# A change to a kernel

A Trainium2 kernel in raw Bass. Each change is traced through the code before it is run; then its result is given, and at the end why.

## The inputs

From the reference program:

~~~python
D_MODEL = 1024
BATCH = 1
SEQ = 128
DEPTH = 2
DEC_BATCH = 1
DEC_SEQ = 256
PAST_LEN = 128
GRID_W = 64
N_EVEN = (DEPTH + 1) // 2
N_ODD = DEPTH // 2
LRU_WIDTH = D_MODEL // 2
LRU_HEADS = 8
LRU_BLOCK = LRU_WIDTH // LRU_HEADS
LRU_C = 8.0
LRU_CONV = 4
SC_WIDTH = D_MODEL // 2
SC_CONV = 3
IN_WIDTH = 2 * LRU_WIDTH + 3 * SC_WIDTH
N_HEADS = 16
HEAD_DIM = D_MODEL // N_HEADS
WIN_R = 8
WIN_C = 16
Q_BLOCK = 128
D_FF = 2816
N_EXPERTS = 8
TOP_K = 2
EPS = 1e-6
NEG_INF = -1e30
kernel_name = "hybrid_diffusion_rglru_shortconv_natten_moe_step"
~~~

The reference program's inputs, by name, type and shape:

~~~text
x_prompt: float32 [1, 128, 1024]
x_sample: float32 [1, 256, 1024]
state_lru: float32 [1, 1, 2, 512]
cache_k: float32 [1, 1, 16, 128, 64]
cache_v: float32 [1, 1, 16, 128, 64]
c: float32 [1, 1024]
c_ctx: float32 [1024]
norm1_g: float32 [2, 1024]
norm2_g: float32 [2, 1024]
w_mod: float32 [2, 1024, 6144]
b_mod: float32 [2, 6144]
w_in: float32 [1, 1024, 2560]
lru_conv_w: float32 [1, 4, 512]
lru_conv_b: float32 [1, 512]
lru_wa: float32 [1, 2, 8, 64, 64]
lru_ba: float32 [1, 2, 512]
lru_wx: float32 [1, 2, 8, 64, 64]
lru_bx: float32 [1, 2, 512]
lru_lam: float32 [1, 2, 512]
sc_conv_w: float32 [1, 3, 512]
sc_conv_b: float32 [1, 512]
w_out: float32 [1, 1024, 1024]
ffn_w_gate: float32 [1, 1024, 2816]
ffn_w_up: float32 [1, 1024, 2816]
ffn_w_down: float32 [1, 2816, 1024]
w_qkv: float32 [1, 1024, 3072]
w_o: float32 [1, 1024, 1024]
rpb: float32 [1, 16, 15, 31]
w_router: float32 [1, 1024, 8]
moe_w_gate: float32 [1, 8, 1024, 2816]
moe_w_up: float32 [1, 8, 1024, 2816]
moe_w_down: float32 [1, 8, 2816, 1024]
final_g: float32 [1024]
~~~

## The kernel

This version passes the check below. Parts that the changes do not touch are left out, as marked.

~~~python
from contextlib import ExitStack
import numpy as np
import concourse.bass as bass
from concourse import mybir
F32 = mybir.dt.float32
F32R = mybir.dt.float32r
I32 = mybir.dt.int32
U32 = mybir.dt.uint32
ALU = mybir.AluOpType
ACT = mybir.ActivationFunctionType
AX_X = mybir.AxisListType.X
P = 128
D = 1024
KC = D // P
T_PROMPT, T_SAMPLE = 128, 256
TILES = (T_PROMPT + T_SAMPLE) // P
GRID_W = 64
HEADS, HD = 16, 64
WIN_C, RPB_R, RPB_C = 16, 15, 31
LRU_W = 512
LC = LRU_W // P
LRU_C = 8.0
D_FF = 2816
SF = 256
WIDTH = [SF] * (D_FF // SF - 1) + [SF // 2] * 2
START = [sum(WIDTH[:j]) for j in range(len(WIDTH))]
STEPS = len(WIDTH)
PIECES = 4
EXPERTS = 8
EPS = 1e-6
NEG = -1e30
GAP = 2
W = T_PROMPT + GAP + T_SAMPLE
S0 = T_PROMPT + GAP
TOK = [0, S0, S0 + P]
SLOT = 6144
SLOTS = 3
UNIT = 2048
SPLIT = 2 * 2 * KC * 2 * SF
COL = {}
def columns():
    at = 0
    for name, n in (("c", 8), ("c_ctx", 8), ("norm1", 16),
                    ("norm2", 16), ("conv_w", 16), ("conv_b", 4), ("ba", 8), ("bx", 8), ("lam", 8),
                    ("sc_w", 12), ("sc_b", 4), ("state", 8)):
        COL[name] = at
        at += n
    return at
N_COLS = columns()
assert N_COLS <= P
MODS = 6 * D
GROUP = 4 * 256
SHIFT_SCALE = 2 * KC
C_ID, C_BEFORE, C_ONES, C_MASK, C_NEG, C_IOTA = 0, 128, 256, 384, 448, 512
C_TOKEN, C_EXP, C_ROW = C_IOTA + 384, C_IOTA + 387, C_IOTA + 395
N_CONST = C_ROW + 8
WORK = 18560
# ... lines 58 to 74 left out
def hybrid_step(nc, consts, x_prompt, x_sample, state_lru, cache_k, cache_v, c, c_ctx, norm1_g, norm2_g,
# ... lines 76 to 80 left out
    with ctx:
        def sb(name, shape, dt=F32):
            return ctx.enter_context(nc.sbuf_tensor(name, shape, dt))
        def sem(name):
            return ctx.enter_context(nc.semaphore(name))
        hn_rows = nc.dram_tensor("hn_rows", (P * TILES, D), F32, kind="Internal").ap()
        mod_rows = nc.dram_tensor("mod_rows", (2, 2 * MODS), F32, kind="Internal").ap()
        y_rows = nc.dram_tensor("y_rows", (EXPERTS * P * TILES + P, D), F32, kind="Internal").ap()
        ring = sb("ring", [P, SLOTS, SLOT])
        mod_extra = sb("mod_extra", [P, UNIT])
        k_sb = sb("k_sb", [P, N_CONST])
        vec_rows = sb("vec_rows", [P, 2, P])
# ... lines 93 to 98 left out
        stats = sb("stats", [P, 8, 4])
# ... lines 100 to 102 left out
        with ExitStack() as first:
            work = first.enter_context(nc.sbuf_tensor("work", [P, WORK], F32))
            xn = first.enter_context(nc.sbuf_tensor("xn", [P, KC * W], F32))
            hn_t = first.enter_context(nc.sbuf_tensor("hn_t", [P, KC, W], F32))
# ... lines 107 to 111 left out
        def at(off, *dims):
            n = int(np.prod(dims))
            v = work[:, off:off + n]
            if len(dims) == 2:
                v = v.rearrange("p (a b) -> p a b", a=dims[0])
            if len(dims) == 3:
                v = v.rearrange("p (a b c) -> p a b c", a=dims[0], b=dims[1])
            return v
        ident = k_sb[:, C_ID:C_ID + P]
        before = k_sb[:, C_BEFORE:C_BEFORE + P]
        ones = k_sb[:, C_ONES:C_ONES + P]
        xn_tok = xn[:, 0:TILES * D].rearrange("p (t d) -> p t d", t=TILES)
        y_t = xn[:, :].rearrange("p (c w) -> p c w", c=KC)
        PW = W + 3
# ... lines 126 to 145 left out
        bias = at(0, HEADS * 6, GRID_W)
        o = HEADS * 6 * GRID_W
        q_t = at(o, KC, W)
        kk_t = at(o + KC * W, KC, W)
        v_tok = at(o + 2 * KC * W, TILES, D)
        o += 2 * KC * W + TILES * D
        kc_t = at(o, KC, P)
        vc = at(o + D, D)
        s_buf = mod_extra[:, 0:768].rearrange("p (a b) -> p a b", a=2)
        p_buf = mod_extra[:, 768:1536].rearrange("p (a b) -> p a b", a=2)
# ... lines 156 to 162 left out
        def step_buffers(off):
            return at(off, SF), at(off + SF, SF), at(off + 2 * SF, 2, P)
# ... lines 165 to 193 left out
        ps = ctx.enter_context(nc.psum_tensor("ps", [P, 8, 512], F32))
        s_const, s_x, s_vec, s_bd, s_cache, s_bias, s_router = (sem("ld_" + n) for n in
            ("const", "x", "vec", "bd", "cache", "bias", "router"))
# ... lines 197 to 207 left out
        mod_copied, mod_bias_in, mod_row_ok, mod_stored, mod_in = (sem("mod_" + n) for n in
            ("copied", "bias_in", "row_ok", "stored", "rows_in"))
        gains_ok = sem("gains_ok")
        ssq_ok, std_ok, xn_ok = sem("ssq_ok"), sem("std_ok"), sem("xn_ok")
        var_ok = sem("var_ok")
        nt_done = sem("norm_turned")
        hn_dve, hn_act = sem("hn_dve"), sem("hn_act")
# ... lines 215 to 222 left out
        out_ps, res_ok = sem("mix_product"), sem("residual_ok")
# ... lines 224 to 229 left out
        qk_ps, qk_ok, v_ps, v_ok = sem("qk_ps"), sem("qk_ok"), sem("v_ps"), sem("v_ok")
# ... lines 231 to 246 left out
        qk_dve, ctx_d, ot_d, ffn_ps = sem("qk_dve_ok"), sem("ctx_dve_ok"), sem("o_t_dve"), sem("ffn_ps")
# ... lines 248 to 250 left out
        F_IN, F_OUT, F_FFN = 0, 5, 7
        F_QKV = F_FFN + STEPS
        F_O = F_QKV + 6
        F_MOE = F_O + 2
        n_dma = [1] * F_FFN + [2] * STEPS + [1] * (F_MOE - F_QKV)
        def slot_of(n):
            return n % SLOTS
        def filled(n):
            return 16 * sum(n_dma[m] for m in range(n + 1) if m % SLOTS == n % SLOTS)
        def frees(n):
            return n == F_OUT or n == F_O
        def last_use(n):
            if frees(n):
                return ring_free[slot_of(n)], sum(frees(m) for m in range(n + 1) if m % SLOTS == n % SLOTS)
            if n < F_OUT:
                return pj, first_item["xcvbg"[n]] + 4
            if F_FFN <= n < F_QKV:
                return lo_ok, PIECES * (n - F_FFN + 1)
            if F_QKV <= n < F_QKV + 4:
                return qk_ps, 4 * (n - F_QKV + 1)
            if F_QKV + 4 <= n < F_O:
                return v_ps, 3 * (n - F_QKV - 3)
            return out_ps, TILES * {F_OUT + 1: 1, F_O + 1: 3}[n]
        TURNS = STEPS // SLOTS
        BASE_FULL = [16 * sum(n_dma[m] for m in range(F_MOE) if m % SLOTS == s) for s in range(SLOTS)]
        def mod_slot(s):
            return mod_extra[:, :] if s == 3 else ring[:, s, 2 * UNIT:3 * UNIT]
        def slab(n):
            return ring[:, slot_of(n), 0:4096].rearrange("p (k f) -> p k f", k=KC)
        def gate_up_raw(s, j):
            return ring[:, s, 0:4096].rearrange("p (g x) -> p g x", g=2)[:, :, 0:KC * WIDTH[j]]\
                .rearrange("p g (k f) -> p g k f", k=KC)
        def down_raw(s, j):
            return ring[:, s, 4096:4096 + WIDTH[j] // P * D].rearrange("p (f d) -> p f d", d=D)
        def split_piece(j, s, part, n):
            k = slice(n * KC // PIECES, (n + 1) * KC // PIECES)
            return (gate_up_raw(s, j)[:, :, k, :],
                    split[:, j % 2, part, k, 0:2 * WIDTH[j]].rearrange("p k (g f) -> p g k f", g=2))
        def cols_of(j):
            return slice(START[j], START[j] + WIDTH[j])
        kview = "(k p) f -> p k f"
        IN_ORDER = [0, 3, 4, 2, 1]
        QKV_ORDER = [2, 3, 0, 1, 4, 5]
        MOD_SPLIT = [(0, 2), (2, 4), (4, 6), (6, 8), (8, 10), (10, 12)]
        items = []
        for g, (kind, eng) in enumerate((("x", "d"), ("c", "a"), ("gate", "a"), ("v", "d"), ("b", "a"), ("g", "a"))):
            for m in range(16 if kind == "gate" else 4):
# ... lines 298 to 300 left out
        for kind, m, eng in items:
# ... lines 302 to 304 left out
        for n, (kind, m, eng) in enumerate(items):
            first_item.setdefault(kind, n)
        PB = 6
        units = [(t, h) for t in (1, 2, 0) for h in range(HEADS)]
        def reverse(v):
            return v.rearrange("p (t q) -> p t q", t=2)[:, :, ::-1]
        def by_tile(v):
            return v.rearrange("p (t q) -> p t q", t=2)
        block = ctx.enter_context(nc.Block())
        @block.sync
        def _(sp):
            def fill(n, dst, src):
                if n >= SLOTS:
                    sp.wait_ge(*last_use(n - SLOTS))
                sp.dma_start(dst, src).then_inc(ring_full[slot_of(n)], 16)
            def mod_group(src, g, first):
                for s in range(4):
                    if not first:
                        sp.wait_ge(mod_used, g * 4 + (s - 3))
                    sp.dma_start(mod_slot(s).rearrange("p (k f) -> p k f", k=KC),
                                 src(s)).then_inc(mod_full[s], 16)
            w0, w1 = (w_mod[l].rearrange(kview, p=P) for l in range(2))
            mod_group(lambda s: w0[:, :, s * 256:(s + 1) * 256], 0, True)
            mod_group(lambda s: w0[:, :, (4 + s) * 256:(5 + s) * 256], 1, False)
            win = w_in[0].rearrange(kview, p=P)
            for f in range(5):
                g = IN_ORDER[f]
                fill(F_IN + f, slab(F_IN + f), win[:, :, g * 512:(g + 1) * 512])
                lo, hi = MOD_SPLIT[f + 1]
                wl, off = (w0, 0) if hi <= 6 else (w1, 6)
                with sp.Fori(lo, hi) as g:
                    mod_group(lambda s: wl[:, :, bass.ds(((g - off) * 4 + s) * 256, 256)], g, False)
# ... lines 337 to 370 left out
            def gate_up_fill(e, j):
                s = slot_of(F_MOE + j)
                for g, wt in enumerate((wge, wue)):
                    sp.dma_start(gate_up_raw(s, j)[:, g], wt[:, bass.ds(e, 1), :, cols_of(j)]
                                 .rearrange("p e k f -> p (e k) f")).then_inc(ring_full[s], 16)
            def down_fill(e, j):
                s = slot_of(F_FFN + j)
                sp.dma_start(down_raw(s, j), wde[:, bass.ds(e, 1), START[j] // P:(START[j] + WIDTH[j]) // P]
                             .rearrange("p e f d -> p (e f) d")).then_inc(down_full[s], 16)
# ... lines 380 to 418 left out
            def ordered(ins):
                n_chain[0] += 1
                ins.then_inc(chain_p, 1)
                pool.wait_ge(chain_p, n_chain[0])
# ... lines 423 to 429 left out
            def load_mod_bias(g):
                pool.dma_start(mod_bias, bias_rows[g * GROUP:(g + 1) * GROUP].partition_broadcast(2))\
                    .then_inc(mod_bias_in, 16)
            def load_mod_rows(a, b, count):
                pool.wait_ge(mod_stored, 16 * count)
                for g in range(2):
                    pool.dma_start(vec_rows[0:b - a, g, :],
                                   mod_rows[g, a * P:b * P].rearrange("(r p) -> r p", p=P)).then_inc(mod_in, 16)
# ... lines 438 to 459 left out
            def gather(k, col):
                table = (idx_a, idx_b)[k]
                pool.tensor_copy(idx_now[:, k:k + 1], table[:, col]).then_inc(idx_ok[k], 1)
            def gather_rows(k):
                pool.indirect_dma_start(
                    out=xg[k], out_offset=None, in_=hn_rows,
                    in_offset=bass.IndirectOffsetOnAxis(ap=idx_now[:, k:k + 1], axis=0),
                ).then_inc(gathered[k], 16)
# ... lines 468 to 488 left out
        def _(act):
            n_chain = [0]
            def ordered(ins):
                n_chain[0] += 1
                ins.then_inc(chain_a, 1)
                act.wait_ge(chain_a, n_chain[0])
# ... lines 495 to 523 left out
            act.activation(cond[:, :, 1], cols[:, COL["c"]:COL["c"] + 8], ACT.Silu).then_inc(cond_ok, 1)
            def mod_out(*groups):
                for g in groups:
                    if g:
                        act.wait_ge(mod_stored, 16 * g)
                    for hf in range(2):
                        act.wait_ge(mod_used, 4 * g + 2 * hf + 2)
                        act.activation(mod_row[:, 512 * hf:512 * hf + 512], ps[0:2, 6 + hf, :],
                                       ACT.Copy).then_inc(mod_copied, 1)
            def squares(n):
                if n == 0:
                    act.wait_ge(s_x, 32)
                else:
                    act.wait_ge(res_ok, n * TILES)
                for t in range(TILES):
                    act.activation(xn_tok[:, t, :], x[:, t, :], ACT.Square,
                                   accum_out=stats[:, n, t:t + 1]).then_inc(ssq_ok, 1)
            def norm(n):
                if n:
                    squares(n)
                act.wait_ge(var_ok, n + 1)
                act.activation(stats[:, n, 0:3], stats[:, n, 0:3], ACT.Sqrt).then_inc(std_ok, 1)
                if n == 4:
                    return
                act.wait_ge(gains_ok, n + 1)
                base = (n // 2) * 48 + (n % 2) * 24
                for ci in range(KC):
                    if ci % 2:
                        act.wait_ge(nt_done, n * KC + ci + 1)
                        for g, (lo, hi, plo) in enumerate(((0, T_PROMPT, 0), (S0, W, P))):
                            ins = act.activation(hn_t[:, ci, lo:hi], ps[:, ci, plo:plo + hi - lo], ACT.Identity,
                                                 bias=modv[:, base + ci, g:g + 1], scale=gains[:, ci, g:g + 1])
                        ins.then_inc(hn_act, 1)
            def gate_in(n):
                at_ = (n // 2) * MODS + (3 * (n % 2) + 2) * D
                if n:
                    act.wait_ge(res_ok, n * TILES)
                else:
                    act.wait_ge(mod_stored, 16 * (2 * MODS // GROUP))
                for g in range(2):
                    act.dma_start(gate_b[:, g, :], mod_rows[g, at_:at_ + D].partition_broadcast(P)).then_inc(gb_ok, 16)
            act.sem_inc(mod_copied, 2)
            squares(0)
            mod_out(0, 1)
            norm(0)
            act.wait_ge(lam_e, 1)
            act.activation(lamz, lamz, ACT.Exp).then_inc(lam_e, 1)
            mods_before = {"c": (2, 3), "gate": (4, 5), "g": (8, 9)}
            for n, (kind, m, eng) in enumerate(items):
                if eng != "a":
                    continue
# ... lines 575 to 591 left out
                if kind == "gate" and m == 15:
                    act.wait_ge(lam_ok, 1)
                    for d in range(2):
                        if d:
                            act.wait_ge(mix_ok, 1)
                        act.wait_ge(ev_a, [v for (s, v), it in zip(ev_n, items) if it[:2] == ("gate", 15)][0])
                        for ch in range(LC):
                            act.activation(dec[:, ch, :], gr[d][:, ch, :], ACT.Exp,
# ... lines 600 to 603 left out
                        ins.then_inc(tanh_ok, 1)
                        act.wait_ge(m_ok, d + 1)
                        act.activation(gr[d], gr[d], ACT.Sqrt).then_inc(root_ok, 1)
                        mod_out(6 + d)
            mod_out(10, 11)
            gate_in(0)
            act.wait_ge(zero_ok, 1)
            busy = [y_rows[(e * TILES + 1) * P:(e + 1) * TILES * P, :] for e in range(EXPERTS)]
# ... lines 612 to 616 left out
            def split_high(j, s):
                for n in range(PIECES):
                    raw, high = split_piece(j, s, 0, n)
                    act.activation(high, raw, ACT.Copy).then_inc(hi_ok, 1)
            def split_high_ffn(j):
                n = F_FFN + j
                act.wait_ge(ring_full[slot_of(n)], filled(n))
                split_high(j, slot_of(n))
            act.wait_ge(y_ok, 1)
            act.wait_ge(st_t, 1)
            split_high_ffn(0)
            split_high_ffn(1)
            norm(1)
            act.wait_ge(nt_done, 2 * KC)
            act.wait_ge(hn_dve, 2 * 4)
            act.wait_ge(hn_act, 2 * 4)
            for t in range(TILES):
                act.activation(hn_hi[:, :, TOK[t]:TOK[t] + P], hn_t[:, :, TOK[t]:TOK[t] + P],
                               ACT.Copy).then_inc(hx_hi, 1)
            gate_in(1)
            def silu(k, j, count, buf):
                act.wait_ge(gu_ready[k], count + 1)
                act.activation(buf[0][:, 0:WIDTH[j]], ps[:, 0, 0:WIDTH[j]], ACT.Silu).then_inc(silu_ok[k], 1)
            for j in range(STEPS):
# ... lines 641 to 646 left out
            for n in range(16):
                if n % 2:
                    act.wait_ge(qk_ps, n + 1)
                    m = n % 8
                    if n < 8:
                        act.activation(kk_t[:, m, :], ps[:, n % 6, 0:W], ACT.Copy).then_inc(qk_ok, 1)
                    else:
                        act.activation(q_t[:, m, 0:P], ps[:, n % 6, 0:P], ACT.Copy, scale=HD ** -0.5)
                        act.activation(by_tile(q_t[:, m, S0:W]), reverse(ps[:, n % 6, S0:W]), ACT.Copy,
                                       scale=HD ** -0.5).then_inc(qk_ok, 1)
            for n in range(6):
                if n % 2:
                    act.wait_ge(v_ps, n + 1)
                    f, t = n // 3, n % 3
                    act.activation(v_tok[:, t, f * 512:(f + 1) * 512], ps[:, n, :], ACT.Copy).then_inc(v_ok, 1)
            act.wait_ge(v_ok, 3)
            act.wait_ge(v_dve_ok, 3)
            act.dma_start(new_v[0, 0].rearrange("h s d -> s h d"),
                          v_tok[:, 0, :].rearrange("p (h d) -> p h d", h=HEADS)).then_inc(st_kv, 16)
            act.wait_ge(kt_ok, 1)
            act.dma_start(new_k[0, 0].rearrange("h s d -> s h d"),
# ... lines 668 to 714 left out
            def turned_in(k, count):
                act.wait_ge(xg_turned[k], count)
                for hf in range(2):
                    ins = act.activation(xg_hi[k][:, 4 * hf:4 * hf + 4, :],
                                         ps[:, 6 + hf, :].rearrange("p (a b) -> p a b", a=4), ACT.Copy)
                ins.then_inc(xgt_a[k], 1)
# ... lines 721 to 731 left out
                def split_ahead(j, of_round):
                    s = slot_of(F_MOE + j)
                    act.wait_ge(ring_full[s], of_round * (32 * TURNS) + (BASE_FULL[s] + 32 * (j // SLOTS + 1)))
                    split_high(j, s)
# ... lines 736 to 777 left out
        def _(dve):
            n_chain = [0]
            def ordered(ins):
                n_chain[0] += 1
                ins.then_inc(chain_d, 1)
                dve.wait_ge(chain_d, n_chain[0])
            def col(name, n):
                return cols[:, COL[name] + n:COL[name] + n + 1]
            def mod_columns(a, b, bank):
                dve.wait_ge(vec_t, 2 if a == 0 else 3)
                dve.tensor_copy(modv[:, a:b, :],
                                ps[:, bank, 0:2 * P].rearrange("p (g m) -> p m g", g=2)[:, 0:b - a, :]).then_inc(mod_ok, 1)
            def set_gains(n):
                base = (n // 2) * 48 + (n % 2) * 24 + 8
                name = ("norm1", "norm2")[n % 2]
                g0 = COL[name] + 8 * (n // 2)
                if n:
                    dve.wait_ge(hn_act, 4 * n)
                dve.scalar_tensor_tensor(out=gains[:, :, :], in0=modv[:, base:base + 8, :], scalar=1.0,
                                         in1=cols[:, g0:g0 + 8].unsqueeze(2).to_broadcast([P, 8, 2]),
                                         op0=ALU.add, op1=ALU.mult).then_inc(gains_ok, 1)
            def norm(n):
                if n < 4:
                    set_gains(n)
                dve.wait_ge(ssq_ok, TILES * (n + 1))
                st = stats[:, n, 0:3]
                dve.tensor_scalar(st, st, 1.0 / D, EPS, ALU.mult, ALU.add).then_inc(var_ok, 1)
                dve.wait_ge(std_ok, n + 1)
                ordered(dve.reciprocal(st, st))
                if n == 4:
                    return
                for t in range(TILES):
                    dve.tensor_scalar(xn_tok[:, t, :], x[:, t, :], stats[:, n, t:t + 1], None, ALU.mult).then_inc(xn_ok, 1)
                base = (n // 2) * 48 + (n % 2) * 24
                dve.wait_ge(gains_ok, n + 1)
                for ci in range(0, KC, 2):
                    dve.wait_ge(nt_done, n * KC + ci + 1)
                    for g, (lo, hi, plo) in enumerate(((0, T_PROMPT, 0), (S0, W, P))):
                        ins = dve.tensor_scalar(hn_t[:, ci, lo:hi], ps[:, ci, plo:plo + hi - lo],
                                                gains[:, ci, g:g + 1], modv[:, base + ci, g:g + 1], ALU.mult, ALU.add)
                    ins.then_inc(hn_dve, 1)
            def residual(n, bank):
                dve.wait_ge(gb_ok, 32 * (n + 1))
                for t in range(TILES):
                    dve.wait_ge(out_ps, n * TILES + t + 1)
                    for hf in range(2):
                        lo, hi = hf * 512, hf * 512 + 512
                        b = ps[:, bank(t, hf), :]
                        dve.tensor_tensor(b, b, gate_b[:, min(t, 1), lo:hi], ALU.mult).then_inc(chain_d, 1)
                        n_chain[0] += 1
                    dve.wait_ge(chain_d, n_chain[0])
                    for hf in range(2):
                        lo, hi = hf * 512, hf * 512 + 512
                        ins = dve.tensor_tensor(x[:, t, lo:hi], x[:, t, lo:hi], ps[:, bank(t, hf), :], ALU.add)
                        if hf == 0:
                            n_chain[0] += 1
                            ins.then_inc(chain_d, 1)
                        else:
                            ins.then_inc(res_ok, 1)
            dve.wait_ge(vec_t, 1)
            dve.tensor_copy(cols[:, 0:N_COLS], ps[:, 0, 0:N_COLS]).then_inc(cols_ok, 1)
            dve.wait_ge(cols_ok, 1)
            lam = cols[:, COL["lam"]:COL["lam"] + 2 * LC]
            ordered(dve.scalar_tensor_tensor(out=lamz, in0=lam, scalar=-1.0, in1=lam, op0=ALU.mult, op1=ALU.min))
            dve.tensor_scalar(lamp, lam, -1.0, 0.0, ALU.mult, ALU.max).then_inc(lam_e, 1)
            mod_columns(0, SHIFT_SCALE, 6)
            dve.wait_ge(mod_ok, 1)
            dve.wait_ge(s_x, 32)
            norm(0)
            dve.wait_ge(lam_e, 2)
# ... lines 848 to 920 left out
            dve.tensor_copy(st_rows[0:8, :], ps[0:8, 7, 0:P]).then_inc(st_r, 1)
            def split_low(j, s, count, pieces):
                for n in pieces:
                    raw, high = split_piece(j, s, 0, n)
                    _, low = split_piece(j, s, 1, n)
                    dve.wait_ge(hi_ok, count + (n + 1))
                    dve.tensor_tensor(low, raw, high.bitcast(F32), ALU.subtract).then_inc(lo_ok, 1)
            def split_low_ffn(j, pieces):
                split_low(j, slot_of(F_FFN + j), PIECES * j, pieces)
            for j in range(2):
                split_low_ffn(j, range(PIECES))
            mod_columns(SHIFT_SCALE, 96, 6)
            residual(0, lambda t, hf: 3 * hf + t)
            dve.wait_ge(mod_ok, 2)
            norm(1)
            dve.wait_ge(nt_done, 2 * KC)
            for t in range(TILES):
                tok = slice(TOK[t], TOK[t] + P)
                dve.wait_ge(hx_hi, t + 1)
                dve.tensor_tensor(hn_lo[:, :, tok], hn_t[:, :, tok], hn_hi[:, :, tok].bitcast(F32),
                                  ALU.subtract).then_inc(hx_lo, 1)
            def hidden(k, j, count, buf):
                w = WIDTH[j]
                dve.wait_ge(silu_ok[k], count + 1)
                dve.tensor_tensor(buf[1][:, 0:w], buf[0][:, 0:w], ps[:, 0, w:2 * w], ALU.mult).then_inc(h_ok[k], 1)
            def hidden_turned(k, j, count, buf):
                w = WIDTH[j]
                dve.wait_ge(h_turned[k], count + 1)
                dve.tensor_copy(buf[2][:, 0:w // P, :], ps[:, 1, 0:w].rearrange("p (f t) -> p f t", t=P))\
                    .then_inc(ht_ok[k], 1)
# ... lines 951 to 956 left out
                    hidden_turned(k, j, j, ffn_buf)
                    if ahead:
                        split_low_ffn(j + 2, range(PIECES // 2, PIECES))
            residual(1, lambda t, hf: 2 + 2 * t + hf)
            norm(2)
            for n in range(0, 16, 2):
                dve.wait_ge(qk_ps, n + 1)
                m = n % 8
                if n < 8:
                    dve.tensor_copy(kk_t[:, m, :], ps[:, n % 6, 0:W]).then_inc(qk_dve, 1)
                else:
                    dve.tensor_scalar(q_t[:, m, 0:P], ps[:, n % 6, 0:P], HD ** -0.5, None, ALU.mult)
                    dve.tensor_scalar(by_tile(q_t[:, m, S0:W]), reverse(ps[:, n % 6, S0:W]), HD ** -0.5, None,
                                      ALU.mult).then_inc(qk_dve, 1)
            dve.wait_ge(kt_ps, 1)
            dve.tensor_copy(k_out, ps[:, 6:8, :].rearrange("p a b -> p (a b)")).then_inc(kt_ok, 1)
            for n in range(0, 6, 2):
                dve.wait_ge(v_ps, n + 1)
                f, t = n // 3, n % 3
                dve.tensor_copy(v_tok[:, t, f * 512:(f + 1) * 512], ps[:, n, :]).then_inc(v_dve_ok, 1)
            dve.wait_ge(ctx_t, 1)
            dve.tensor_copy(kc_t[:, 0:4, :], ps[:, 6, :].rearrange("p (a b) -> p a b", a=4)).then_inc(ctx_d, 1)
            dve.wait_ge(bias_ok, 1)
            for u, (t, h) in enumerate(units):
# ... lines 981 to 1077 left out
            def turned_in(k, count):
                dve.wait_ge(xgt_a[k], count)
                for hf in range(2):
                    c_ = slice(4 * hf, 4 * hf + 4)
                    ins = dve.tensor_tensor(xg_lo[k][:, c_, :], ps[:, 6 + hf, :].rearrange("p (a b) -> p a b", a=4),
                                            xg_hi[k][:, c_, :].bitcast(F32), ALU.subtract)
                ins.then_inc(xgt_d[k], 1)
# ... lines 1085 to 1090 left out
                def split_ahead(j, of_round, pieces):
                    split_low(j, slot_of(F_MOE + j), of_round * (PIECES * STEPS) + PIECES * (STEPS + j), pieces)
# ... lines 1093 to 1124 left out
            for t in range(TILES):
# ... lines 1126 to 1129 left out
                ordered(dve.tensor_tensor(a, a, gate_b[:, min(t, 1), :], ALU.mult))
                dve.tensor_tensor(x[:, t, :], x[:, t, :], a, ALU.add).then_inc(res_ok, 1)
            dve.wait_ge(res_ok, 4 * TILES)
            norm(4)
            dve.wait_ge(s_fin, 16)
# ... lines 1135 to 1138 left out
        def _(pe):
            def turn(dst, src):
                return pe.transpose(dst, src, ident[0:src.shape[0], 0:src.shape[0]])
            def norm(n):
                pe.wait_ge(xn_ok, TILES * (n + 1))
                for ci in range(KC):
                    for t in range(TILES):
                        ins = turn(ps[:, ci, t * P:(t + 1) * P], xn_tok[:, t, ci * P:(ci + 1) * P])
                    ins.then_inc(nt_done, 1)
            def hn_ready(n):
                pe.wait_ge(hn_dve, 4 * (n + 1))
                pe.wait_ge(hn_act, 4 * (n + 1))
            def mod_groups(lo, hi):
                with pe.Fori(lo, hi) as g:
                    for s in range(4):
                        if s % 2 == 0:
                            pe.wait_ge(mod_copied, g * 2 + (s // 2 + 1))
                        pe.wait_ge(mod_full[s], g * 16 + 16)
                        wt = mod_slot(s).rearrange("p (k f) -> p k f", k=KC)
                        for k in range(KC):
                            ins = pe.matmul(ps[0:2, 6 + s // 2, (s % 2) * 256:(s % 2 + 1) * 256], cond[:, k, :],
                                            wt[:, k, :], start=(k == 0), stop=(k == KC - 1))
                        ins.then_inc(mod_used, 1)
            def turn_mod_rows(n_rows, count):
                pe.wait_ge(mod_in, count)
                for g in range(2):
                    ins = turn(ps[:, 6, g * P:g * P + n_rows], vec_rows[0:n_rows, g, :])
                ins.then_inc(vec_t, 1)
            def full(n):
                pe.wait_ge(ring_full[slot_of(n)], filled(n))
            pe.wait_ge(s_const, 16)
            pe.wait_ge(s_vec, 16 * 12)
            turn(ps[:, 0, 0:N_COLS], vec_rows[0:N_COLS, 0, :]).then_inc(vec_t, 1)
            pe.wait_ge(cond_ok, 2)
            mod_groups(0, 2)
            turn_mod_rows(SHIFT_SCALE, 32)
            pe.wait_ge(mod_ok, 1)
            norm(0)
            hn_ready(0)
            pe.wait_ge(gap_ok, 3)
            fill_n = {"x": 0, "c": 1, "v": 2, "b": 3, "g": 4}
            after = {"x": (2, 4), "c": (4, 6), "v": (6, 8), "b": (8, 10), "g": (10, 12)}
            for n, (kind, m, eng) in enumerate(items):
                if n >= PB:
                    pe.wait_ge(*ev_n[n - PB])
                if kind == "gate":
                    if n == first_item["gate"]:
                        pe.wait_ge(s_bd, 16 * 8)
                    pe.wait_ge(xc_ok, m % 4 + 1)
                    pe.matmul(ps[:, n % PB, 0:W], bd[:, m, :], xc[:, m % 4, :], start=True, stop=True).then_inc(pj, 1)
                    continue
                f = fill_n[kind]
# ... lines 1191 to 1194 left out
                                    start=(k == 0), stop=(k == KC - 1))
                ins.then_inc(pj, 1)
                if m == 3:
                    mod_groups(*after[kind])
            def product(n_sub, base_fill, lhs, bank):
                for f in range(2):
                    n = base_fill + f
                    full(n)
                    for t in range(TILES):
                        for k in range(KC):
                            ins = pe.matmul(ps[:, bank(t, f), :], lhs[:, k, TOK[t]:TOK[t] + P], slab(n)[:, k, :],
                                            start=(k == 0), stop=(k == KC - 1))
                        if f == 1:
                            ins.then_inc(out_ps, 1)
                    if f == 0:
                        ins.then_inc(ring_free[slot_of(n)], 1)
                        if n == F_OUT:
                            turn_mod_rows(96 - SHIFT_SCALE, 64)
            pe.wait_ge(ev_a, ev_n[-1][1])
            pe.wait_ge(st_ok, 2)
            pe.wait_ge(mod_copied, 2 + 2 * (2 * MODS // GROUP))
            turn(ps[0:8, 7, 0:P], st8).then_inc(st_t, 1)
            pe.wait_ge(y_ok, 1)
            product(0, F_OUT, y_t, lambda t, f: 3 * f + t)
            def gate_up(j, hi, lo, k):
                w = WIDTH[j]
                for c_ in range(KC):
                    for n, (xt, part) in enumerate(((hi, 0), (hi, 1), (lo, 0))):
                        ins = pe.matmul(ps[:, 0, 0:2 * w], xt(c_), split[:, j % 2, part, c_, 0:2 * w],
                                        start=(c_ == 0 and n == 0), stop=(c_ == KC - 1 and n == 2))
                ins.then_inc(gu_ready[k], 1)
            def turn_hidden(k, j, count, buf):
                pe.wait_ge(h_ok[k], count + 1)
                for f in range(WIDTH[j] // P):
                    ins = turn(ps[:, 1, f * P:(f + 1) * P], buf[1][:, f * P:(f + 1) * P])
                ins.then_inc(h_turned[k], 1)
            def down(s, j, k, count, buf):
                pe.wait_ge(ht_ok[k], count + 1)
                last = WIDTH[j] // P - 1
                for f in range(last + 1):
                    for hf in range(2):
                        ins = pe.matmul(ps[:, 2 + 2 * k + hf, :], buf[2][:, f, :],
                                        down_raw(s, j)[:, f, hf * 512:(hf + 1) * 512],
                                        start=(j == 0 and f == 0), stop=(j == STEPS - 1 and f == last))
                return ins
# ... lines 1240 to 1299 left out
            for u in range(n_units + 2):
                if u < n_units:
# ... lines 1302 to 1304 left out
                        pe.wait_ge(s_ok, 2 * (u - 1))
                    q = q_t[r:r + 64, ci, TOK[t]:TOK[t] + P]
                    if t:
                        pe.matmul(ps[:, u % 2, 0:256], q, kk_t[r:r + 64, ci, S0:W], start=True, stop=True)
                        ins = pe.matmul(ps[:, u % 2, 256:384], q, kc_t[r:r + 64, ci, :], start=True, stop=True)
                    else:
                        ins = pe.matmul(ps[:, u % 2, 0:P], q, kk_t[r:r + 64, ci, 0:P], start=True, stop=True)
                    ins.then_inc(sc_ps, 1)
# ... lines 1313 to 1376 left out
            def turn_gathered(k, count):
                pe.wait_ge(gathered[k], count)
                for c_ in range(KC):
                    ins = turn(ps[:, 6 + c_ // 4, (c_ % 4) * P:(c_ % 4 + 1) * P], xg[k][:, c_ * P:(c_ + 1) * P])
                ins.then_inc(xg_turned[k], 1)
# ... lines 1382 to 1424 left out
_INS = ['x_prompt', 'x_sample', 'state_lru', 'cache_k', 'cache_v', 'c', 'c_ctx', 'norm1_g', 'norm2_g', 'w_mod', 'b_mod',
# ... lines 1426 to 1428 left out
_OUTS = [(1, 128, 1024), (1, 256, 1024), (1, 1, 2, 512), (1, 1, 16, 128, 64), (1, 1, 16, 128, 64)]
def kernel(**inputs):
# ... lines 1431 to 1434 left out
    args = [nc.dram_tensor("shape_constants_dram", (P, N_CONST), F32, kind="ExternalInput").ap()]
    for name in _INS:
        a = np.ascontiguousarray(inputs[name])
        arrays[f"in_{name}_dram"] = a
        args.append(nc.dram_tensor(f"in_{name}_dram", a.shape, mybir.dt.from_np(a.dtype), kind="ExternalInput").ap())
    for i, shape in enumerate(_OUTS):
        args.append(nc.dram_tensor(f"out_{i}_dram", shape, F32, kind="ExternalOutput").ap())
# ... lines 1442 to 1445 left out
~~~

## The check

Each version is built for the chip and then run in the instruction-level simulator with its race detector on. The run must end, and the outputs must be finite and agree with the reference within bounds. A version can fail by a data race, a semaphore race, a deadlock, NaN or inf, wrong values, a read of memory that it has not written, or a refusal by the build. The simulator fills memory that was never written with NaN and refuses most reads of bytes that still belong to an earlier tile.

## Change 1, to the kernel above

~~~diff
--- before.py
+++ after.py
@@ -146,10 +146,10 @@
         bias = at(0, HEADS * 6, GRID_W)
         o = HEADS * 6 * GRID_W
         q_t = at(o, KC, W)
-        kk_t = at(o + KC * W, KC, W)
-        v_tok = at(o + 2 * KC * W, TILES, D)
+        kk_t = at(o + KC * W, KC, W + P)
+        kc_t = kk_t[:, :, W:W + P]
+        v_tok = at(o + 2 * KC * W + D, TILES, D)
         o += 2 * KC * W + TILES * D
-        kc_t = at(o, KC, P)
         vc = at(o + D, D)
         s_buf = mod_extra[:, 0:768].rearrange("p (a b) -> p a b", a=2)
         p_buf = mod_extra[:, 768:1536].rearrange("p (a b) -> p a b", a=2)
@@ -208,7 +208,8 @@
         mod_copied, mod_bias_in, mod_row_ok, mod_stored, mod_in = (sem("mod_" + n) for n in
             ("copied", "bias_in", "row_ok", "stored", "rows_in"))
         gains_ok = sem("gains_ok")
-        ssq_ok, std_ok, xn_ok = sem("ssq_ok"), sem("std_ok"), sem("xn_ok")
+        ssq_ok, std_ok, rms_ok = sem("ssq_ok"), sem("std_ok"), sem("rms_ok")
+        xn_ok, xn_act = sem("xn_ok"), sem("xn_act_ok")
         var_ok = sem("var_ok")
         nt_done = sem("norm_turned")
         hn_dve, hn_act = sem("hn_dve"), sem("hn_act")
@@ -291,7 +292,7 @@
         kview = "(k p) f -> p k f"
         IN_ORDER = [0, 3, 4, 2, 1]
         QKV_ORDER = [2, 3, 0, 1, 4, 5]
-        MOD_SPLIT = [(0, 2), (2, 4), (4, 6), (6, 8), (8, 10), (10, 12)]
+        MOD_SPLIT = {"x": (4, 6), "c": (6, 8), "v": (8, 10), "b": (10, 12), "g": ()}
         items = []
         for g, (kind, eng) in enumerate((("x", "d"), ("c", "a"), ("gate", "a"), ("v", "d"), ("b", "a"), ("g", "a"))):
             for m in range(16 if kind == "gate" else 4):
@@ -325,12 +326,15 @@
                                  src(s)).then_inc(mod_full[s], 16)
             w0, w1 = (w_mod[l].rearrange(kview, p=P) for l in range(2))
             mod_group(lambda s: w0[:, :, s * 256:(s + 1) * 256], 0, True)
-            mod_group(lambda s: w0[:, :, (4 + s) * 256:(5 + s) * 256], 1, False)
+            with sp.Fori(1, 4) as g:
+                mod_group(lambda s: w0[:, :, bass.ds((g * 4 + s) * 256, 256)], g, False)
             win = w_in[0].rearrange(kview, p=P)
             for f in range(5):
                 g = IN_ORDER[f]
                 fill(F_IN + f, slab(F_IN + f), win[:, :, g * 512:(g + 1) * 512])
-                lo, hi = MOD_SPLIT[f + 1]
+                if not MOD_SPLIT["xcvbg"[f]]:
+                    continue
+                lo, hi = MOD_SPLIT["xcvbg"[f]]
                 wl, off = (w0, 0) if hi <= 6 else (w1, 6)
                 with sp.Fori(lo, hi) as g:
                     mod_group(lambda s: wl[:, :, bass.ds(((g - off) * 4 + s) * 256, 256)], g, False)
@@ -531,11 +535,11 @@
                         act.activation(mod_row[:, 512 * hf:512 * hf + 512], ps[0:2, 6 + hf, :],
                                        ACT.Copy).then_inc(mod_copied, 1)
             def squares(n):
-                if n == 0:
-                    act.wait_ge(s_x, 32)
-                else:
-                    act.wait_ge(res_ok, n * TILES)
                 for t in range(TILES):
+                    if n == 0:
+                        act.wait_ge(s_x, 32)
+                    else:
+                        act.wait_ge(res_ok, (n - 1) * TILES + t + 1)
                     act.activation(xn_tok[:, t, :], x[:, t, :], ACT.Square,
                                    accum_out=stats[:, n, t:t + 1]).then_inc(ssq_ok, 1)
             def norm(n):
@@ -545,6 +549,10 @@
                 act.activation(stats[:, n, 0:3], stats[:, n, 0:3], ACT.Sqrt).then_inc(std_ok, 1)
                 if n == 4:
                     return
+                act.wait_ge(rms_ok, n + 1)
+                act.activation(xn_tok[:, 1, :], x[:, 1, :], ACT.Copy, scale=stats[:, n, 1:2]).then_inc(xn_act, 1)
+                if n == 0:
+                    mod_out(3)
                 act.wait_ge(gains_ok, n + 1)
                 base = (n // 2) * 48 + (n % 2) * 24
                 for ci in range(KC):
@@ -564,11 +572,11 @@
                     act.dma_start(gate_b[:, g, :], mod_rows[g, at_:at_ + D].partition_broadcast(P)).then_inc(gb_ok, 16)
             act.sem_inc(mod_copied, 2)
             squares(0)
-            mod_out(0, 1)
+            mod_out(0, 1, 2)
             norm(0)
             act.wait_ge(lam_e, 1)
             act.activation(lamz, lamz, ACT.Exp).then_inc(lam_e, 1)
-            mods_before = {"c": (2, 3), "gate": (4, 5), "g": (8, 9)}
+            mods_before = {"c": (4, 5), "gate": (6, 7), "g": (10, 11)}
             for n, (kind, m, eng) in enumerate(items):
                 if eng != "a":
                     continue
@@ -604,8 +612,7 @@
                         ins.then_inc(tanh_ok, 1)
                         act.wait_ge(m_ok, d + 1)
                         act.activation(gr[d], gr[d], ACT.Sqrt).then_inc(root_ok, 1)
-                        mod_out(6 + d)
-            mod_out(10, 11)
+                        mod_out(8 + d)
             gate_in(0)
             act.wait_ge(zero_ok, 1)
             busy = [y_rows[(e * TILES + 1) * P:(e + 1) * TILES * P, :] for e in range(EXPERTS)]
@@ -625,7 +632,6 @@
             act.wait_ge(y_ok, 1)
             act.wait_ge(st_t, 1)
             split_high_ffn(0)
-            split_high_ffn(1)
             norm(1)
             act.wait_ge(nt_done, 2 * KC)
             act.wait_ge(hn_dve, 2 * 4)
@@ -633,6 +639,7 @@
             for t in range(TILES):
                 act.activation(hn_hi[:, :, TOK[t]:TOK[t] + P], hn_t[:, :, TOK[t]:TOK[t] + P],
                                ACT.Copy).then_inc(hx_hi, 1)
+            split_high_ffn(1)
             gate_in(1)
             def silu(k, j, count, buf):
                 act.wait_ge(gu_ready[k], count + 1)
@@ -649,7 +656,7 @@
                     act.wait_ge(qk_ps, n + 1)
                     m = n % 8
                     if n < 8:
-                        act.activation(kk_t[:, m, :], ps[:, n % 6, 0:W], ACT.Copy).then_inc(qk_ok, 1)
+                        act.activation(kk_t[:, m, 0:W], ps[:, n % 6, 0:W], ACT.Copy).then_inc(qk_ok, 1)
                     else:
                         act.activation(q_t[:, m, 0:P], ps[:, n % 6, 0:P], ACT.Copy, scale=HD ** -0.5)
                         act.activation(by_tile(q_t[:, m, S0:W]), reverse(ps[:, n % 6, S0:W]), ACT.Copy,
@@ -803,10 +810,11 @@
                 st = stats[:, n, 0:3]
                 dve.tensor_scalar(st, st, 1.0 / D, EPS, ALU.mult, ALU.add).then_inc(var_ok, 1)
                 dve.wait_ge(std_ok, n + 1)
-                ordered(dve.reciprocal(st, st))
+                dve.reciprocal(st, st).then_inc(rms_ok, 1)
+                dve.wait_ge(rms_ok, n + 1)
                 if n == 4:
                     return
-                for t in range(TILES):
+                for t in (0, 2):
                     dve.tensor_scalar(xn_tok[:, t, :], x[:, t, :], stats[:, n, t:t + 1], None, ALU.mult).then_inc(xn_ok, 1)
                 base = (n // 2) * 48 + (n % 2) * 24
                 dve.wait_ge(gains_ok, n + 1)
@@ -816,9 +824,9 @@
                         ins = dve.tensor_scalar(hn_t[:, ci, lo:hi], ps[:, ci, plo:plo + hi - lo],
                                                 gains[:, ci, g:g + 1], modv[:, base + ci, g:g + 1], ALU.mult, ALU.add)
                     ins.then_inc(hn_dve, 1)
-            def residual(n, bank):
+            def residual(n, bank, tiles=range(TILES)):
                 dve.wait_ge(gb_ok, 32 * (n + 1))
-                for t in range(TILES):
+                for t in tiles:
                     dve.wait_ge(out_ps, n * TILES + t + 1)
                     for hf in range(2):
                         lo, hi = hf * 512, hf * 512 + 512
@@ -840,7 +848,7 @@
             lam = cols[:, COL["lam"]:COL["lam"] + 2 * LC]
             ordered(dve.scalar_tensor_tensor(out=lamz, in0=lam, scalar=-1.0, in1=lam, op0=ALU.mult, op1=ALU.min))
             dve.tensor_scalar(lamp, lam, -1.0, 0.0, ALU.mult, ALU.max).then_inc(lam_e, 1)
-            mod_columns(0, SHIFT_SCALE, 6)
+            mod_columns(0, SHIFT_SCALE, 0)
             dve.wait_ge(mod_ok, 1)
             dve.wait_ge(s_x, 32)
             norm(0)
@@ -927,8 +935,7 @@
                     dve.tensor_tensor(low, raw, high.bitcast(F32), ALU.subtract).then_inc(lo_ok, 1)
             def split_low_ffn(j, pieces):
                 split_low(j, slot_of(F_FFN + j), PIECES * j, pieces)
-            for j in range(2):
-                split_low_ffn(j, range(PIECES))
+            split_low_ffn(0, range(PIECES))
             mod_columns(SHIFT_SCALE, 96, 6)
             residual(0, lambda t, hf: 3 * hf + t)
             dve.wait_ge(mod_ok, 2)
@@ -939,6 +946,7 @@
                 dve.wait_ge(hx_hi, t + 1)
                 dve.tensor_tensor(hn_lo[:, :, tok], hn_t[:, :, tok], hn_hi[:, :, tok].bitcast(F32),
                                   ALU.subtract).then_inc(hx_lo, 1)
+            split_low_ffn(1, range(PIECES))
             def hidden(k, j, count, buf):
                 w = WIDTH[j]
                 dve.wait_ge(silu_ok[k], count + 1)
@@ -957,13 +965,15 @@
                     hidden_turned(k, j, j, ffn_buf)
                     if ahead:
                         split_low_ffn(j + 2, range(PIECES // 2, PIECES))
-            residual(1, lambda t, hf: 2 + 2 * t + hf)
+                    if j == STEPS - 1 and k:
+                        residual(1, lambda t, hf: 2 + 2 * t + hf, (k - 1,))
+            residual(1, lambda t, hf: 2 + 2 * t + hf, (TILES - 1,))
             norm(2)
             for n in range(0, 16, 2):
                 dve.wait_ge(qk_ps, n + 1)
                 m = n % 8
                 if n < 8:
-                    dve.tensor_copy(kk_t[:, m, :], ps[:, n % 6, 0:W]).then_inc(qk_dve, 1)
+                    dve.tensor_copy(kk_t[:, m, 0:W], ps[:, n % 6, 0:W]).then_inc(qk_dve, 1)
                 else:
                     dve.tensor_scalar(q_t[:, m, 0:P], ps[:, n % 6, 0:P], HD ** -0.5, None, ALU.mult)
                     dve.tensor_scalar(by_tile(q_t[:, m, S0:W]), reverse(ps[:, n % 6, S0:W]), HD ** -0.5, None,
@@ -1140,11 +1150,15 @@
             def turn(dst, src):
                 return pe.transpose(dst, src, ident[0:src.shape[0], 0:src.shape[0]])
             def norm(n):
-                pe.wait_ge(xn_ok, TILES * (n + 1))
-                for ci in range(KC):
-                    for t in range(TILES):
+                for t in range(TILES):
+                    if t == 1:
+                        pe.wait_ge(xn_act, n + 1)
+                    else:
+                        pe.wait_ge(xn_ok, 2 * n + 1 + t // 2)
+                    for ci in range(KC):
                         ins = turn(ps[:, ci, t * P:(t + 1) * P], xn_tok[:, t, ci * P:(ci + 1) * P])
-                    ins.then_inc(nt_done, 1)
+                        if t == TILES - 1:
+                            ins.then_inc(nt_done, 1)
             def hn_ready(n):
                 pe.wait_ge(hn_dve, 4 * (n + 1))
                 pe.wait_ge(hn_act, 4 * (n + 1))
@@ -1159,10 +1173,10 @@
                             ins = pe.matmul(ps[0:2, 6 + s // 2, (s % 2) * 256:(s % 2 + 1) * 256], cond[:, k, :],
                                             wt[:, k, :], start=(k == 0), stop=(k == KC - 1))
                         ins.then_inc(mod_used, 1)
-            def turn_mod_rows(n_rows, count):
+            def turn_mod_rows(n_rows, count, bank):
                 pe.wait_ge(mod_in, count)
                 for g in range(2):
-                    ins = turn(ps[:, 6, g * P:g * P + n_rows], vec_rows[0:n_rows, g, :])
+                    ins = turn(ps[:, bank, g * P:g * P + n_rows], vec_rows[0:n_rows, g, :])
                 ins.then_inc(vec_t, 1)
             def full(n):
                 pe.wait_ge(ring_full[slot_of(n)], filled(n))
@@ -1170,14 +1184,15 @@
             pe.wait_ge(s_vec, 16 * 12)
             turn(ps[:, 0, 0:N_COLS], vec_rows[0:N_COLS, 0, :]).then_inc(vec_t, 1)
             pe.wait_ge(cond_ok, 2)
-            mod_groups(0, 2)
-            turn_mod_rows(SHIFT_SCALE, 32)
+            mod_groups(0, 3)
+            turn_mod_rows(SHIFT_SCALE, 32, 0)
+            mod_groups(3, 4)
+            pe.wait_ge(mod_copied, 2 + 2 * 4)
             pe.wait_ge(mod_ok, 1)
             norm(0)
             hn_ready(0)
             pe.wait_ge(gap_ok, 3)
             fill_n = {"x": 0, "c": 1, "v": 2, "b": 3, "g": 4}
-            after = {"x": (2, 4), "c": (4, 6), "v": (6, 8), "b": (8, 10), "g": (10, 12)}
             for n, (kind, m, eng) in enumerate(items):
                 if n >= PB:
                     pe.wait_ge(*ev_n[n - PB])
@@ -1195,7 +1210,8 @@
                                     start=(k == 0), stop=(k == KC - 1))
                 ins.then_inc(pj, 1)
                 if m == 3:
-                    mod_groups(*after[kind])
+                    if MOD_SPLIT[kind]:
+                        mod_groups(*MOD_SPLIT[kind])
             def product(n_sub, base_fill, lhs, bank):
                 for f in range(2):
                     n = base_fill + f
@@ -1209,7 +1225,7 @@
                     if f == 0:
                         ins.then_inc(ring_free[slot_of(n)], 1)
                         if n == F_OUT:
-                            turn_mod_rows(96 - SHIFT_SCALE, 64)
+                            turn_mod_rows(96 - SHIFT_SCALE, 64, 6)
             pe.wait_ge(ev_a, ev_n[-1][1])
             pe.wait_ge(st_ok, 2)
             pe.wait_ge(mod_copied, 2 + 2 * (2 * MODS // GROUP))
@@ -1305,8 +1321,7 @@
                         pe.wait_ge(s_ok, 2 * (u - 1))
                     q = q_t[r:r + 64, ci, TOK[t]:TOK[t] + P]
                     if t:
-                        pe.matmul(ps[:, u % 2, 0:256], q, kk_t[r:r + 64, ci, S0:W], start=True, stop=True)
-                        ins = pe.matmul(ps[:, u % 2, 256:384], q, kc_t[r:r + 64, ci, :], start=True, stop=True)
+                        ins = pe.matmul(ps[:, u % 2, 0:384], q, kk_t[r:r + 64, ci, S0:W + P], start=True, stop=True)
                     else:
                         ins = pe.matmul(ps[:, u % 2, 0:P], q, kk_t[r:r + 64, ci, 0:P], start=True, stop=True)
                     ins.then_inc(sc_ps, 1)
~~~

### Trace

1. Hunks in the diff's order.
- `kk_t` grows to `(KC, W + P)`, `kc_t` becomes its last P columns, and `v_tok` moves up by D (`work`).
- Semaphores `rms_ok` and `xn_act` are added.
- `MOD_SPLIT` becomes a dict.
- The sync queue loads mod groups 1 to 3 in a `Fori(1, 4)` and then two groups per fill of x, c, v, b.
- `squares(n)` waits on `res_ok` tile by tile (`xn_tok`, `stats`).
- ACT `norm` scales tile 1 of `xn_tok` and runs `mod_out(3)` when n is 0.
- The ACT order of `mod_out` moves: 0, 1, 2, then 3, 4/5, 6/7, 8+d, 10/11.
- `split_high_ffn(1)` and `split_low_ffn(1)` move after the norm.
- `kk_t` copies are limited to `0:W`.
- DVE `norm` increments `rms_ok` and scales tiles 0 and 2 only.
- `residual` takes `tiles`, and `residual(1)` is spread over the last FFN step.
- The first `mod_columns` and `turn_mod_rows` use PSUM bank 0.
- PE `norm` runs tile-outer.
- PE mod groups are regrouped, with a new wait `mod_copied` at 10.
- The score matmul reads 384 columns at once.

2. Layout. With W = 386, `kk_t` starts at o + 3088 and takes 8·514 = 4112 columns, ending at o + 7200. `v_tok` starts at o + 6176 + 1024 = o + 7200 and ends at o + 10272. `vc` starts at o + 6176 + 3072 + 1024 = o + 10272. The regions abut and do not overlap. The total is as before, since `vc` has not moved.

3. Score matmul. `S0:W + P` is 130:514, or 384 columns: 256 sample keys and then 128 cached ones. The output `ps[:, u % 2, 0:384]` is 1536 bytes in one bank. `kc_t[:, 0:4, :]` is written by `tensor_copy` with matching shape (P, 4, 128). The waits before the first score and the writer of the other half are left out.

4. Does the regrouped modulation deadlock? ACT seeds `mod_copied` with 2. PE group g waits for 2g+1 and 2g+2, so it needs group g-1 copied. Groups 0 to 2 run against ACT `mod_out(0, 1, 2)`. Group 2's copy waits `mod_stored` at 32. `turn_mod_rows(16, 32, 0)` needs groups 0 and 1 stored: 16·128 = 2048 = 2·GROUP. Group 3 waits `mod_copied` 7 and 8, which group 2's copies give. ACT reaches `mod_out(3)` after `rms_ok`, which needs DVE's `mod_columns` on `vec_t` 2, already issued by PE before group 3. PE's wait for 10 is 2 + 8, all four groups. No cycle appears in the printed lines; the Pool order of bias and store is left out.

5. Later groups. After x, PE runs 4 and 5; ACT copies them before c. After c come 6 and 7, copied before gate. After v come 8 and 9, copied by `mod_out(8 + d)`. After b come 10 and 11; group 11 waits for group 10's copy, which ACT makes after evicting b, whose matmuls PE has already issued. All twelve are copied, and the later PE wait of 26 is met. On sync, group g slot s waits `mod_used` at 4g+s-3, the use of that slot by group g-1. `(4, 6)` takes `w0`, and `(6, 8)` takes `w1` with off 6. These counts hold.

6. Bank 0 for the first row transpose. The earlier transpose into bank 0 is read by DVE's copy to `cols`. PE passes `cond_ok` 2 before the mod groups, and `cond` is computed from `cols`; the `cols_ok` wait before it falls in left-out lines. Then `norm(0)` overwrites bank 0 only after `mod_ok` 1, DVE's read. Banks 6 and 7 are covered by `mod_copied` 10.

7. Norm split. DVE raises `rms_ok` n+1 on the reciprocal and waits for it. ACT waits for the same value before reading `stats[:, n, 1:2]`. PE waits `xn_ok` 2n+1 for tile 0, `xn_act` n+1 for tile 1 and 2n+2 for tile 2. `nt_done` rises only in the t = 2 pass, once per ci, so bank ci is complete at its count. The ACT operand is a [P, 1] scale, a form the Trainium skill's ScalarE page describes for the engine.

8. `squares(n)` for n = 1. The old line was `act.wait_ge(res_ok, n * TILES)`, value 3. The new one is `(n - 1) * TILES + t + 1`, value 1 for t = 0. The write is `act.activation(xn_tok[:, t, :], ...)`, that is `xn` columns 0 to 1023. Question: who else still uses those columns when only tile 0's residual is done?

9. `y_t = xn[:, :].rearrange("p (c w) -> p c w", c=KC)` is a view of the same tensor. `product(0, F_OUT, y_t, ...)` reads `lhs[:, k, TOK[t]:TOK[t] + P]` for every k. For t = 1, TOK is 130: k = 0 reads columns 130 to 257, k = 1 reads 516 to 643, k = 2 reads 902 to 1029. For t = 2, TOK is 258: columns 258 to 385, 644 to 771, and 1030 on. So tile 0 of `xn_tok` covers operands of tiles 1 and 2, because `y_t` is laid out by channel and not by token tile.

10. Is there an order? In the f = 1 pass PE issues t = 0, increments `out_ps` to 1 and goes straight to t = 1 with no wait. DVE `residual(0, ...)` has had `vec_t` 3 from the f = 0 pass; at `out_ps` 1 it does two multiplies and two adds and raises `res_ok` to 1. ACT's `norm(1)` then calls `squares(1)` and writes `xn` 0 to 1023. Nothing in that chain waits for `out_ps` 2 or 3, so PE's 16 matmuls for t = 1 and 2 are unordered with the write.

11. Could something earlier on ACT close it? Before `norm(1)` stand `y_ok`, `st_t` and `split_high_ffn(0)`, whose slot fill is at most tied to an earlier release; none is tied to the end of the product. The removed `split_high_ffn(1)` was no wait on `out_ps` either. `squares` for t = 1 waits `res_ok` 2, implying `out_ps` 2, but still writes columns 1024 to 2047, which t = 2 reads (k = 2 to 5). The race stays open, and on time it is likely to overlap: eight fp32 matmuls of 512 columns per tile against four 512-column DVE operations.

12. Remaining places. `split_high_ffn(1)` and `split_low_ffn(1)` keep their `hi_ok` order, 0 then 1. `residual(1, ..., (k - 1,))` waits `out_ps` 3 + t + 1 and uses banks 2 + 2t + hf, separate per tile; the surrounding PE loop is left out.

13. Weighing. The modulation regrouping, the layout and the norm split close on the printed lines. The per-tile wait in `squares(1)` lets ACT overwrite `xn` while PE still reads `y_t` from it, with no semaphore between, on every schedule. Corrupted products would follow, but the unordered pair is met first. The forecast is a data race in SBUF on `xn` between ACT's square of tile 0 and the mixer's output matmuls for tiles 1 and 2.

Verdict before the run: it fails with a data race (chance of passing: 4 in 100).

### Result

The version failed with a data race.

~~~text
RaceCondition: Single-core race (core 0)
WRITE(xn) without proper synchronization with prior op READ(xn) which is PE instruction #623, but this WRITE is only synchronized with PE instructions through #622.
Prior Instruction I-4651 :  PE Matmult out=[dt.float32@ps_set+2048:[[4096, 128], [1, 512]]] in=[dt.float32@ring_set:[[18432, 128], [1, 512]], dt.float32@xn_set+130:[[3088, 128], [1, 128]]] start_tensor_calc=True stop_tensor_calc=False tile_size=(128, 128) tile_position=(0, 0) 
Current Instruction I-1120 : ACT Activation wait:S[residual_ok]>=1 out=[dt.float32@xn_set:[[3088, 128], [1, 1024]], dt.float32@stats_set+4:[[32, 128], [1, 1]]] in=[dt.float32@x_set:[[3072, 128], [1, 1024]], 0, 1, 0] func=ActivationFunctionType.Square  update:S[ssq_ok]++1
~~~

## Trying a fix

Steps 8 to 10 found it. I-1120 is the square into stats_set+4 (n = 1, t = 0), after residual_ok 1; I-4651 reads xn_set+130 (k = 0, t = 1) for bank 4. At n = 1 the squares are to wait for all three residuals first; n = 3 gets the same wait on a guess, as what its product reads is left out.

~~~diff
--- before.py
+++ after.py
@@ -540,5 +540,5 @@
                         act.wait_ge(s_x, 32)
                     else:
-                        act.wait_ge(res_ok, (n - 1) * TILES + t + 1)
+                        act.wait_ge(res_ok, n * TILES if n % 2 else (n - 1) * TILES + t + 1)
                     act.activation(xn_tok[:, t, :], x[:, t, :], ACT.Square,
                                    accum_out=stats[:, n, t:t + 1]).then_inc(ssq_ok, 1)
~~~

For n = 1 the first square now waits for residual_ok 3, which DVE raises only after out_ps 3, hence after every read of y_t. For n = 3 the value is 9, as before the change. Norms 2 and 4 keep their tile waits. No count changes and no cycle appears. The risk is a second fault that the first hid: the widened score read, the early residual(1) or the final sum, all leaning on left-out lines. Chance of passing: 80 in 100.

The patched version passed the check.

The patched version passed the check, which bears out the cause for n = 1; it was not run on a chip. The patch cures the fault and keeps tile-wise waits for n = 2 and 4. It gives up the overlap of squares with residuals at n = 1 and 3. At n = 3 it rests on a guess: what that product reads is left out, and no run tested that wait alone.

## Why change 1 failed

The rule: before one engine overwrites bytes, every read of their old values by another engine must be ordered ahead of the write, by this wait or by another that already holds. It rests on the Trainium skill's architecture overview: engines run independently, and unsynchronised access to one memory is a real hazard. Before the change `act.wait_ge(res_ok, n * TILES)` protected the squares, since the third residual follows the product's last matmul. On a chip PE could read squares in place of mixer inputs; not run.

The trace in hindsight. Steps 8 to 10 decided it and hold.

Step 11 is wrong in "which t = 2 reads (k = 2 to 5)". For columns 1024 to 2047 the t = 2 reads are k = 2 (1030 to 1157), k = 3 (1416 to 1543) and k = 4 (1802 to 1929); k = 5 starts at 2188.

Step 13 overstates with "close on the printed lines": step 4 left Pool's bias and store order unseen, step 6 relied on an unprinted `cols_ok` wait, and step 3 left the score waits unseen. The patched version passes while it keeps those changes, which settles these doubts for the simulator. No second fault showed.

To carry over. When a wait for all tiles becomes a wait per tile, check every view of the buffer written behind it: a view laid out by channel can place other tiles' unread operands inside one token tile's bytes.
